# A change to a kernel

A Trainium2 kernel in raw Bass. Each change is traced through the code before it is run; then its result is given, and at the end why.

## The inputs

From the reference program:

~~~python
D_MODEL = 2048
BATCH = 1
SEQ = 256
DEPTH = 2
HEAD_DIM = 64
DIFF_HEADS = 8
DIFF_QK = 2 * DIFF_HEADS * HEAD_DIM
DIFF_V_DIM = 2 * HEAD_DIM
DIFF_V = DIFF_HEADS * DIFF_V_DIM
Q_BLOCK = 128
SWA_Q_HEADS = 16
SWA_KV_HEADS = 2
SWA_GROUP = SWA_Q_HEADS // SWA_KV_HEADS
SWA_WINDOW = 128
SWA_BLOCK = 128
SWA_Q = SWA_Q_HEADS * HEAD_DIM
SWA_KV = SWA_KV_HEADS * HEAD_DIM
EVEN_SPLITS = [DIFF_QK, DIFF_QK, DIFF_V, SWA_Q, SWA_KV, SWA_KV]
EVEN_IN = sum(EVEN_SPLITS)
MIX_WIDTH = DIFF_V + SWA_Q
LRU_WIDTH = D_MODEL
LRU_BLOCKS = 8
LRU_BLOCK_DIM = LRU_WIDTH // LRU_BLOCKS
CONV_WIDTH = 4
LRU_C = 8.0
D_FF = 4 * D_MODEL
N_EVEN = (DEPTH + 1) // 2
N_ODD = DEPTH // 2
EPS = 1e-6
DEPTH_2 = 1
ATTN_WIDTH = D_MODEL // 2
SSM_WIDTH = D_MODEL - ATTN_WIDTH
HEAD_DIM_2 = 128
N_HEADS = ATTN_WIDTH // HEAD_DIM_2
ROT_DIM = HEAD_DIM_2 // 4
ROPE_THETA = 500000.0
DILATED_PATTERNS = ((128, 1), (512, 4), (2048, 16))
ATT_BLOCK = 128
SSM_GROUP = 16
SSM_STATE = 64
DT_MIN = 1e-3
def setup_inputs(seed=0):
    out = dict(first_inputs(seed))
    for name, value in second_inputs(seed + 1).items():
        if name != "x":
            out[name + "_2"] = value
    return out
def setup_inputs(seed=0):
    import zlib
    import numpy as np
    out = dict(_drawn_inputs(seed))
    spreads = {}
    factors = {'even_sinks': 3.428,
     'odd_gate_b': 8.0,
     'norm1_g_2': 8.0,
     'a_re_2': 64.0,
     'a_im_2': 57.04,
     'log_dt_2': 64.0,
     'b_re_2': 64.0,
     'b_im_2': 64.0,
     'c_re_2': 64.0,
     'c_im_2': 64.0,
     'b_glu_2': 28.19,
     'norm2_g_2': 7.657,
     'final_g_2': 7.766}
    for name, (base, spread) in spreads.items():
        noise = np.random.default_rng([zlib.crc32(name.encode()), seed]).standard_normal(out[name].shape)
        drawn = base * np.exp(spread * noise) if base else spread * noise
        out[name] = __import__('jax').numpy.asarray(drawn.astype(out[name].dtype))
    for name, factor in factors.items():
        out[name] = (out[name] * factor).astype(out[name].dtype)
    return out
~~~

## The kernel

This version passes the check below. Parts that the changes do not touch are left out, as marked.

~~~python
from collections import namedtuple
from contextlib import ExitStack, contextmanager
import math
import numpy as np
import concourse.bass as bass
# ... lines 6 to 11 stand in the diff
P = 128
SEQ = 256
M = SEQ // P
D = 2048
KT = D // P
CH = 512
# ... lines 18 to 32 left out
C_ARE, C_AIM, C_LDT = 256, 288, 320
# ... lines 34 to 37 left out
SEMAPHORES = {
    "x_loaded0": "the first quarter of x's columns is in SBUF",
# ... lines 40 to 42 left out
    "loaded": "the identity and the first norm's gain are in SBUF (16 a DMA)",
    "rows_loaded": "the parameters that are turned are in SBUF (16 a DMA)",
    "params_loaded": "the other parameters are in SBUF (16 a DMA)",
    "masks_loaded": "the dilated attention's mask and counts are in SBUF",
# ... lines 47 to 53 left out
    "zeros_ready": "ht_h's first two tiles are zero",
    "rows_ready": "dt's rows stand beside the other parameters' rows",
    "eps_ready": "eps_col and guard are written",
    "params_turned": "the parameters are turned in PSUM",
    "col_ready": "the turned parameters, and exp(log dt), are in SBUF",
    "hi_ready": "scalar: the hi part of a unit is written",
    "lo_ready": "vector: the lo part of a unit is written, its slot of the ring is free",
    "unit_used": "tensor: the products with a unit are done, its hi and lo slots are free",
    "half_used": "tensor: the products of a chunk's first token tile are done",
    "half_free_act": "scalar has read a chunk's first token tile out of PSUM",
    "half_free_dve": "vector has read a chunk's first token tile out of PSUM",
    "psum_free_act": "scalar has read a chunk out of its PSUM pair",
    "psum_free_dve": "vector has read a chunk out of its PSUM pair",
    "staged": "vector: a chunk is staged for its turn (squared, gelu or rotary applied)",
# ... lines 68 to 73 stand in the diff
    "tot_ready": "vector: the tokens' sums of squares are added up",
    "root_ready": "scalar: root of the mean square + eps",
    "rs_ready": "vector: its reciprocal, the stage's rms factors",
    "gain_loaded0": "an even chunk of a gain is on all partitions (16 a chunk)",
    "gain_loaded1": "the same for an odd chunk",
    "gain_used": "vector: it is multiplied in",
    "x_ready": "vector: a chunk of the residual stream (of a token tile, in a lead with a norm) is up to date",
    "end_added": "vector: the first half of the last chunk's second token tile is added to x",
    "out_ready_dve": "vector: a chunk of the last two of a token tile is normed",
    "out_ready_act": "scalar: a chunk of the first two",
# ... lines 84 to 88 left out
    "a_qk_hi": "scalar: the hi parts of a pair of heads' q, and of its k in two blocks of a diagonal",
    "a_qk_lo": "vector: their lo parts",
    "a_scores": "tensor: scores of an item of the first layer's attention",
    "a_biased": "vector: scaled, masked, and their maximum is taken; their banks are free",
    "a_exp": "scalar: exp and its sums",
    "a_probs": "vector: the difference of a pair's probabilities, or 1 / sum with the sink",
    "a_scaled": "scalar: a window item's probabilities times 1 / sum",
    "a_turned": "tensor: the probabilities are turned in PSUM",
    "a_copied": "vector: and copied to SBUF",
    "a_mixed": "tensor: the product with v is in PSUM",
    "a_out": "scalar: and in SBUF",
    "o_root": "scalar: roots of the mean squares of some heads",
    "o_normed": "vector: these heads' outputs are normed",
    "o_turned": "tensor: and turned in PSUM",
    "o_hi": "scalar: their hi part",
    "o_lo": "vector: their lo part",
    "w_hi": "scalar: the hi part of two tiles of the window attention",
# ... lines 106 to 110 left out
    "gated": "gpsimd: input gate times xc of a part",
    "gate_free": "scalar: a gate of a part is out of PSUM",
# ... lines 113 to 116 left out
    "lru_driven": "vector: sqrt(1 - a^2) times the gated input of a part",
    "lru_scanned": "vector: the scan of a part",
    "lru_z": "vector: the scan times the y branch",
    "b_raw_loaded": "S5's B is in SBUF",
    "s5_dt": "scalar: exp(log dt)",
    "s5_asked": "gpsimd: the arguments of S5's exp and sin, and |lambda|^2",
    "s5_given": "scalar: their exp and sin",
    "s5_recip": "vector: 1 / |lambda|^2",
    "c_loaded": "a group's C is in SBUF (64 a group)",
    "b_padded": "gpsimd: a group's B and a B at their places among zeros",
    "b_turned": "tensor: these and C are turned in PSUM",
    "b_copied": "scalar: the turned B and a B are in SBUF",
    "c_copied": "scalar: the turned C is in SBUF",
    "c_scaled": "gpsimd: and C a",
    "k0_ready": "tensor: C B of a group is in PSUM",
    "k0_copied": "scalar: and in SBUF",
# ... lines 133 to 135 left out
    "rot_stored": "a group's rotations are",
    "b_zeroed": "gpsimd: b_w and decays are zero",
    "decayed": "scalar: a group's decays are in decays, zero at each state's first place",
    "b_loaded": "a group's B is back in SBUF (128 a group)",
    "cw_loaded": "a group's C is (16 a group)",
    "rot_loaded0": "an even group's rotations are (16 a group)",
    "rot_loaded1": "an odd group's rotations are (16 a group)",
# ... lines 143 to 145 left out
    "bu_summed": "vector: and its two parts are added up",
    "scanned": "vector: a group's scans",
    "rot_used": "vector: they are turned forth, the rotations are read",
# ... lines 149 to 155 left out
    "y_hi": "scalar: the hi part of two tiles of it",
    "y_lo": "vector: the lo part",
    "gate_ready": "scalar: the tanh of the glu's gate, of two tiles",
    "z_ready": "vector: four times the gate times gelu(y)",
    "z_hi": "scalar: the hi part of two tiles of that",
    "z_lo": "vector: the lo part",
    "d_scores": "tensor: scores of an item of the dilated attention",
    "d_biased": "vector: scaled, masked, and their maximum; the bank is free",
    "d_exp": "scalar: exp",
    "d_probs": "vector: times the counts, summed, 1 / sum",
    "d_scaled": "scalar: times 1 / sum",
# ... lines 167 to 177 left out
TILES = ((0, 0), (1, 0), (0, 1), (1, 1), (2, 0), (2, 1), (3, 0), (3, 1))
# ... lines 179 to 183 left out
    def add(self, name, k=1):
        self.n[name] = self.n.get(name, 0) + k
        return self.at(name)
    def any(self, name, back=0):
        return self.n.get(name, 0) > back
    def at(self, name, back=0):
        value = self.n.get(name, 0) - back
        return value if self.turn is None or not self.stride.get(name) else self.turn * self.stride[name] + value
    @contextmanager
    def loop(self, turn, trips, **stride):
        before = dict(self.n)
# ... lines 195 to 201 left out
def build(nc, i, out):
# ... lines 203 to 213 left out
    with ExitStack() as ctx:
        base = 18688
        K = 1024
        def at(name, offset, shape, dt=F32):
            return nc.alloc_sbuf_tensor_at(name, [P] + shape, dt, offset=base + int(offset * K))
# ... lines 219 to 224 left out
        xres, acc = at("xres", 128, [M, D]), at("acc", 144, [M, D])
        stg, tmp = at("stg", 160, [M, CH]), at("tmp", 164, [M, CH])
# ... lines 227 to 238 left out
        v_swa, k_swa = at("v_swa", 189, [M, P]), at("k_swa", 190, [2, SEQ])
        prow = at("prow", 190, [3, P])
        o_diff, junk = at("o_diff", 192, [M, 1024]), at("junk", 200, [P])
        qk0, v0 = at("qk0", 96, [24, SEQ]), at("v0", 120, [M, 1024])
# ... lines 243 to 247 left out
        qk2, v2, u2 = at("qk2", 96, [16, SEQ]), at("v2", 112, [M, 1024]), at("u2", 120, [8, SEQ])
# ... lines 249 to 258 left out
        h_re, t_1, t_2, g_re = (s5_v[:, j].rearrange("p (j n) -> p j n", j=4) for j in range(4))
        g_im, h_im = at("g_im", 187.5, [4, HALF])[:], at("h_im", 189.5, [4, HALF])[:]
        decays = at("decays", 200, [4, HALF])
        b_w, c_w = at("b_w", 177, [4, 2, P]), at("c_w", 185, [5, P])
# ... lines 263 to 268 stand in the diff
        turn_ps = ctx.enter_context(nc.psum_tensor("turn_ps", [P, 4, SEQ], F32))
        misc_ps = ctx.enter_context(nc.psum_tensor("misc_ps", [P, 2, CH], F32))
        scratch_b = nc.dram_tensor("scratch_b", (8, P, 4 * P), F32).ap()
        scratch_c = nc.dram_tensor("scratch_c", (8, P, 5 * P), F32).ap()
        scratch_r = nc.dram_tensor("scratch_r", (8, P, 8 * HALF), F32).ap()
        sems = {name: ctx.enter_context(nc.semaphore(name)) for name in SEMAPHORES}
# ... lines 275 to 283 left out
        ITEMS = [(pr, m) for pr in range(4) for m in range(M)]
# ... lines 285 to 292 left out
        def pairs(ap):
            return ap.rearrange("p k (two n) -> p k n two", two=2)
        def natural(ap):
            return ap.rearrange("p k (n two) -> p k n two", two=2)
# ... lines 297 to 300 left out
        HEADS = ([("window", pr, m) for pr in range(8) for m in range(M)]
                 + [("diff", pr, m) for pr in range(8) for m in range(M)])
# ... lines 303 to 325 left out
        def roots(a, e):
            return stat[:, SUB:SUB + 16].rearrange("p (m h) -> p m h", m=M)[:, :, a:e]
        class Program:
            BANKS = ((turn_ps[:].rearrange("p (a two) s -> p a (two s)", two=2), pair[0][:]), (pair[1][:], misc_ps[:]))
            TURNED = ("copy", "relu2", "gelu", "rope", "up", "kv")
            BY = {"kv": "psum_free_act", "copy": "psum_free_act", "relu2": "psum_free_act", "gelu": "psum_free_act",
                  "rope": "psum_free_act", "tokens": "psum_free_act", "silu": "psum_free_act",
                  "sum": "psum_free_dve", "first": "psum_free_dve", "up": "psum_free_dve", "add": "psum_free_dve", "set": "psum_free_dve", "into": "psum_free_dve"}
            STAGED = {"kv": "psum_free_act", "copy": "psum_free_act", "up": "psum_free_dve",
# ... lines 335 to 340 left out
                    with self.T.loop(turn, trips, **stride):
                        yield turn
            def nothing(self, *_, **__):
                pass
# ... lines 345 to 350 stand in the diff
                return 4 if prev.kind == "rope" or prev.kind == "gelu" == kind else min(3, units - 2)
            def lead_psum(self, k):
                if k % 3 == 0:
# ... lines 354 to 361 left out
            HALF = {"psum_free_act": "half_free_act", "psum_free_dve": "half_free_dve"}
# ... lines 363 to 365 left out
        class Sync(Program):
# ... lines 367 to 375 left out
            def params(self, step):
                if step == 0:
                    for dst, src in (
# ... lines 379 to 390 left out
                    ):
                        self.eng.dma_start(dst, src).then_inc(sems["rows_loaded"], 16)
                    return
                for dst, src in (
# ... lines 395 to 403 left out
                ):
                    self.eng.dma_start(dst, src).then_inc(sems["params_loaded"], 16)
            def unit(self, src, width=CH):
# ... lines 407 to 410 left out
                self.eng.dma_start(dst, src).then_inc(sems[f"raw{u % RAW_SLOTS}"], 16)
                self.T.add("unit")
            def chunk(self, kind, w, units=8, width=CH, lead=None, slot=None, prep=None, order=None, **_):
                src, t0, col0 = w
                if lead and lead.kind == "post":
                    self.T.add("x_ready", len(TILES))
                cols = slice(col0, col0 + width) if isinstance(col0, int) else bass.ds(col0, width)
                for j in range(units):
# ... lines 419 to 423 left out
                    tiles = slice(t0 + k, t0 + k + each) if isinstance(t0, int) else bass.ds(t0 + k, each)
                    self.unit(src[:, tiles, cols], width)
# ... lines 426 to 506 left out
            def final(self):
# ... lines 508 to 514 left out
                self.eng.wait_ge(sems["stored"], 16 * 4 * M)
        class Scalar(Program):
            unsquared = None
            def setup(self):
# ... lines 519 to 524 left out
                nc.scalar.activation(col[:, 0:32], misc_ps[:, 0, 0:32], ACT.Copy).then_inc(sems["col_ready"], 1)
# ... lines 526 to 537 left out
            def conv(self):
# ... lines 539 to 545 left out
                nc.scalar.activation(hi[:, r], raw[:, slot], ACT.Copy).then_inc(sems["hi_ready"], 1)
                T.add("unit")
            def evac(self, kind, ps, m, dst=None, width=CH):
                T, by = self.T, self.BY[kind]
# ... lines 550 to 553 left out
                if by == "psum_free_act":
# ... lines 555 to 572 left out
                    a.then_inc(sems[by if m else self.HALF[by]], 1)
                if m == 0:
                    return
                if kind == "gelu":
                    self.eng.wait_ge(sems[by], T.at(by))
                    nc.scalar.activation(tmp[:], stg[:], ACT.Square).then_inc(sems["gelu_a"], 1)
# ... lines 579 to 587 left out
            def square_sums(self, n):
                self.eng.wait_ge(sems["psum_free_dve"], self.T.at("psum_free_dve"))
                self.eng.wait_ge(sems["squared"], self.T.at("squared"))
                for m in range(M):
                    a = nc.scalar.activation(stg[:, m], acc[:, m, n * CH:(n + 1) * CH], ACT.Square,
# ... lines 593 to 595 left out
            def split(self, to):
# ... lines 597 to 600 left out
                    self.eng.wait_ge(sems["split_done"], T.at("split_done"))
# ... lines 602 to 606 left out
                elif to[0] == "lru":
                    pass
                elif to[0] in ("plain", "halves"):
                    self.eng.wait_ge(sems["turned"], T.at("turned"))
                    if to[0] == "plain":
                        a = nc.scalar.activation(to[1], turn_ps[:], ACT.Copy)
                    else:
                        a = nc.scalar.activation(to[1].rearrange("p k (two n) -> p k two n", two=2),
                                                 turn_ps[:].rearrange("p k (n two) -> p k two n", two=2), ACT.Copy)
                    a.then_inc(sems["split_done"], 1)
                    if to[0] == "halves" and not self.paired:
                        self.eng.wait_ge(sems["split_done"], T.at("split_done", -1))
                        self.pair_up(0)
                elif to[0] is not None:
                    self.eng.wait_ge(sems["turned"], T.at("turned"))
                    nc.scalar.activation(to[0], turn_ps[:], ACT.Copy).then_inc(sems["split_hi"], 1)
                    T.add("split_hi")
# ... lines 624 to 632 left out
            def split_conv(self, to):
                T, done = self.T, "conv_done" if to[0] == "conv" else "lru_z"
                self.eng.wait_ge(sems[done], T.add(done))
                nc.scalar.activation(ht_h[:, to[1]:to[1] + 4], conv_o[:], ACT.Copy, scale=1.0 if to[0] == "conv" else 0.5
                                     ).then_inc(sems["split_hi"], 1)
                T.add("split_hi")
            def chunk(self, kind, w, units=8, width=CH, prev=None, lead=None, to=None, dst=None, n=0, ss=True,
                      more=False, final=False, gate=None, lru=None, constant=False, slot=None, slot1=None, prep=None, bank=0,
                      stage=None, tail=False, parts=(), xlead=None, order=None, **_):
                T, ps = self.T, pair[bank]
                T.add("pe", units)
# ... lines 644 to 650 left out
                else:
                    at = self.turn_slot(prev, units, kind)
                    for j in range(units - AHEAD + 1 if tail else units):
                        if j == units - 1 and kind != "flip":
# ... lines 655 to 674 left out
                        if j == (0 if units == 4 else 1) and self.unsquared is not None:
# ... lines 676 to 679 left out
                        if j == (4 if units == 8 else 1) and stage is not None and n < NCH - 1:
                            for k in ((0, 1) if n == 0 else (n + 1,)):
                                name, l = STAGES[stage]
                                self.load_gain(4 * stage + k, i[name][l, k * CH:(k + 1) * CH])
# ... lines 684 to 690 stand in the diff
                        if j == 3 and prev and prev.kind == "flip":
                            self.flip_hi(prev)
                        if prev and (prev.to[0], j) in (("conv", at + 3), ("lru", at + 2)):
                            self.split_conv(prev.to)
# ... lines 695 to 698 left out
                        if j in (1, 2) and gate is not None:
                            self.gate(gate, j - 1)
# ... lines 701 to 712 left out
                    return
                if final:
                    return
                if kind in self.TURNED:
# ... lines 717 to 722 stand in the diff
                self.eng.wait_ge(sems["split_done"], T.at("split_done"))
                for half, banks in enumerate(self.BANKS[prev.width % 2]):
                    a = nc.scalar.activation(halves[:, half], banks[:, :, SEQ:2 * SEQ], ACT.Copy)
                a.then_inc(sems["flip_read"], 1)
            def flip_hi(self, prev):
                T = self.T
                self.eng.wait_ge(sems["staged"], T.add("staged"))
                nc.scalar.activation(prev.to[0], stg[:].rearrange("p m (f s) -> p (m f) s", s=SEQ), ACT.Copy
                                     ).then_inc(sems["split_hi"], 1)
                T.add("split_hi")
                T.add("split_done")
            def load_gain(self, q, src):
# ... lines 735 to 738 left out
                nc.scalar.dma_start(gains[q % 2], src.partition_broadcast(P)).then_inc(sems[f"gain_loaded{q % 2}"], 16)
# ... lines 740 to 783 left out
            def out_square(self, m):
                T, free = self.T, ("half_free_dve", "psum_free_dve")[m]
                self.eng.wait_ge(sems[free], T.at(free))
                self.eng.wait_ge(sems["squared"], T.at("squared"))
                nc.scalar.activation(stg[:, m], acc[:, m, 3 * CH:4 * CH], ACT.Square, accum_out=st(SS + 4 * m + 3)
                                     ).then_inc(sems["squared"], 1)
                T.add("squared")
            def x_square(self, half, m):
                T, w = self.T, 2 * CH
                self.eng.wait_ge(sems["x_ready"], T.n["x_base"] + TILES.index((2 * half + 1, m)) + 1)
                self.eng.wait_ge(sems["squared"], T.at("squared"))
                nc.scalar.activation(stg[:].rearrange("p m n -> p (m n)"), xres[:, m, half * w:(half + 1) * w], ACT.Square,
                                     accum_out=st(SSX + 4 * m + half)).then_inc(sems["squared"], 1)
                T.add("squared")
            def part_square(self, p):
                self.eng.wait_ge(sems["psum_free_dve"], self.T.at("psum_free_dve"))
                self.eng.wait_ge(sems["squared"], self.T.at("squared"))
                for m in range(M):
                    a = nc.scalar.activation(stg[:, m], xres[:, m, p * CH:(p + 1) * CH], ACT.Square,
# ... lines 803 to 805 left out
            def late_hi(self, lead, p, plain=False):
                T, src = self.T, self.late_psum(p, plain)
                for h in range(2):
                    self.eng.wait_ge(sems["turned"], T.add("turned"))
                    for k in range(2):
                        t = 4 * p + 2 * h + k
                        c = lead.gain_col + t
                        a = nc.scalar.activation(lead.x_hi[:, t], src[h][:, k], ACT.Copy, scale=col[:, c:c + 1])
                    a.then_inc(sems["split_hi"], 1)
                    T.add("split_hi")
# ... lines 816 to 821 left out
            def tile_hi(self, lead, p, m):
                T, src, tok = self.T, self.lead_psum(TILES.index((p, m))), slice(m * P, (m + 1) * P)
                for h in range(2):
# ... lines 825 to 829 left out
                    a.then_inc(sems["split_hi"], 1)
# ... lines 831 to 837 left out
            def first_hi(self, lead, n):
                T, src = self.T, self.part_psum(n)
                self.eng.wait_ge(sems["turned"], T.add("turned"))
                for k in range(4):
# ... lines 842 to 844 left out
                    if k % 2:
                        a.then_inc(sems["split_hi"], 1)
# ... lines 847 to 871 left out
            def gate(self, c, g):
# ... lines 873 to 927 left out
                    self.eng.wait_ge(sems["split_done"], self.T.at("split_done"))
# ... lines 929 to 984 left out
            def prepare(self, g, j):
                if j == 3 and g < 8:
# ... lines 987 to 992 left out
                    for ri in range(2):
                        turned = pair[1][:, 1, ri * P:(ri + 1) * P].rearrange("p (j h q) -> p j h q", h=2, q=16)
                        to = c_out[:, ri].rearrange("p (j h q) -> p j h q", h=2, q=16)
                        for h in range(2):
                            half = slice(64 * h, 64 * h + 64)
# ... lines 998 to 1017 left out
                    self.eng.wait_ge(sems["split_done"], self.T.at("split_done"))
# ... lines 1019 to 1065 left out
            def y_hi(self, n):
                tiles = slice(2 * Y_ORDER[n], 2 * Y_ORDER[n] + 2)
                self.eng.wait_ge(sems["y_gelu"], (1, 1, 2, 3)[n])
                nc.scalar.activation(natural(yt_h[:, tiles]), pairs(u2[:, tiles]), ACT.Copy).then_inc(sems["y_hi"], 1)
# ... lines 1070 to 1079 left out
            def glu_gate(self, half):
                self.eng.wait_ge(sems["unit_used"], self.glu_base + 4 * half + 4)
# ... lines 1082 to 1112 left out
            def final(self):
                T = self.T
                for m in range(M):
# ... lines 1116 to 1130 left out
                    for n in range(2):
                        y = acc[:, m, n * CH:(n + 1) * CH]
                        nc.scalar.activation(y, y, ACT.Copy, scale=st(RS + m)).then_inc(sems["out_ready_act"], 1)
                self.eng.wait_ge(sems["out_ready_act"], 4)
                nc.scalar.dma_start(out_v[:, 1, CH:2 * CH], acc[:, 1, CH:2 * CH]).then_inc(sems["stored"], 16)
        class Vector(Program):
# ... lines 1137 to 1153 left out
            def conv(self):
# ... lines 1155 to 1159 left out
                nc.vector.tensor_tensor(lo[:, r], raw[:, slot], hi[:, r].bitcast(F32),
                                        ALU.subtract).then_inc(sems["lo_ready"], 1)
                T.add("unit")
            def evac(self, kind, ps, m, dst=None, width=CH, pe=None):
                T, by = self.T, self.BY[kind]
                if m == 0:
                    self.half_chunk(kind)
                else:
                    T.add(by)
                if by == "psum_free_act":
                    if m == 0:
                        return
                    if kind == "relu2":
                        self.eng.wait_ge(sems[by], T.at(by))
                        nc.vector.tensor_tensor(stg[:], stg[:], stg[:], ALU.mult).then_inc(sems["staged"], 1)
                        T.add("staged")
                    elif kind == "gelu":
                        self.eng.wait_ge(sems["gelu_a"], T.add("gelu_a"))
                        nc.vector.scalar_tensor_tensor(tmp[:], tmp[:], GELU_1 / GELU_3, stg[:], ALU.add, ALU.mult
                                                       ).then_inc(sems["gelu_b"], 1)
                        T.add("gelu_b")
                    elif kind == "rope":
                        self.rope()
                    return
                if m == 0:
                    if kind == "up":
# ... lines 1186 to 1189 left out
                if kind == "up":
                    a = nc.vector.scalar_tensor_tensor(stg[:, m], ps[:, m], st(RS + m), stg[:, m], ALU.mult, ALU.mult)
                elif kind == "first":
                    a = nc.vector.tensor_scalar(dst[:, m], ps[:, m], st(RS2 + m), None, ALU.mult)
                elif kind == "sum":
                    a = nc.vector.scalar_tensor_tensor(dst[:, m], ps[:, m], st(RS2 + m), dst[:, m], ALU.mult, ALU.add)
                elif kind == "set":
# ... lines 1197 to 1199 left out
                a.then_inc(sems[by if m else self.HALF[by]], 1)
            def gelu_finish(self):
                T = self.T
                self.eng.wait_ge(sems["gelu_a"], T.add("gelu_a"))
                nc.vector.scalar_tensor_tensor(stg[:], tmp[:], 1.0, stg[:], ALU.add, ALU.mult).then_inc(sems["staged"], 1)
                T.add("staged")
            def rope(self):
                self.eng.wait_ge(sems["psum_free_act"], self.T.at("psum_free_act"))
                heads = stg[:].rearrange("p m (h d) -> p m h d", d=P)
                x1, x2 = heads[:, :, :, 0:16], heads[:, :, :, 16:32]
                q = tmp[:].rearrange("p m n -> p (m n)")[:, 0:512].rearrange("p (a m h d) -> p a m h d", a=4, m=M, h=4)
                for a, (xx, t) in enumerate(((x1, K_COS), (x2, K_SIN), (x2, K_COS), (x1, K_SIN))):
                    c = small[:, t:t + 32].rearrange("p (m d) -> p m d", m=M).unsqueeze(2).to_broadcast([P, M, 4, 16])
# ... lines 1213 to 1215 left out
                nc.vector.tensor_tensor(x1, q[:, 0], q[:, 1], ALU.subtract)
# ... lines 1217 to 1219 left out
            def split(self, to):
# ... lines 1221 to 1237 left out
                    a = nc.vector.tensor_copy(to[1], turn_ps[:, 0:to[1].shape[1]])
                else:
                    self.eng.wait_ge(sems["split_hi"], T.add("split_hi"))
# ... lines 1241 to 1246 stand in the diff
                for half, banks in enumerate(self.BANKS[prev.width % 2]):
                    a = nc.vector.tensor_tensor(sums[:, half], banks[:, :, 0:SEQ], sums[:, half], ALU.add)
                a.then_inc(sems["summed"], 1)
                T.add("summed")
            def flip_square(self, prev):
                T = self.T
                self.eng.wait_ge(sems["summed"], T.at("summed"))
                nc.vector.scalar_tensor_tensor(stg[:], stg[:], 0.0, stg[:], ALU.max, ALU.mult).then_inc(sems["staged"], 1)
                T.add("staged")
            def flip_lo(self, prev):
                T = self.T
                self.eng.wait_ge(sems["split_hi"], T.add("split_hi"))
                nc.vector.tensor_tensor(prev.to[1], stg[:].rearrange("p m (f s) -> p (m f) s", s=SEQ),
                                        prev.to[0].bitcast(F32), ALU.subtract).then_inc(sems["split_done"], 1)
# ... lines 1261 to 1279 left out
            def split_conv(self, to):
                T, kind, t0 = self.T, *to
                self.eng.wait_ge(sems["split_hi"], T.add("split_hi"))
                to_l, to_h = ht_l[:, t0:t0 + 4], ht_h[:, t0:t0 + 4].bitcast(F32)
                if kind == "conv":
                    a = nc.vector.tensor_tensor(to_l, conv_o[:], to_h, ALU.subtract)
                else:
                    a = nc.vector.scalar_tensor_tensor(to_l, conv_o[:], 0.5, to_h, ALU.mult, ALU.subtract)
                a.then_inc(sems["split_done"], 1)
            def chunk(self, kind, w, units=8, width=CH, prev=None, lead=None, to=None, dst=None, n=0, ss=True,
                      more=False, final=False, gate=None, lru=None, constant=False, slot=None, slot1=None, bank=0,
                      stage=None, tail=False, parts=(), xlead=None, order=None, **_):
                T, ps = self.T, pair[bank]
                T.add("pe", units)
# ... lines 1294 to 1300 left out
                else:
                    at = self.turn_slot(prev, units, kind)
                    for j in range(units - AHEAD + 1 if tail else units):
                        if j == units - 1 and kind != "flip":
# ... lines 1305 to 1309 left out
                        if lead and j == units - 3:
# ... lines 1311 to 1315 left out
                            self.heads_at(slot1 + j)
                        if order and j >= WINDOW_AT:
                            self.split_window(j - WINDOW_AT)
                        if j == 2 and final and n:
# ... lines 1320 to 1326 stand in the diff
                        if prev and prev.to[0] == "conv" and j in (at + 1, at + 2):
                            self.conv_tap(prev.to[1], j - at)
                        if prev and (prev.to[0], j) in (("conv", at + 3), ("lru", at + 2)):
                            self.split_conv(prev.to)
# ... lines 1331 to 1364 left out
            def post_lead(self, lead):
# ... lines 1366 to 1395 left out
                halves = st(SSX, 8).rearrange("p (m n) -> p m n", m=M)[:, :, 0:2]
                nc.vector.tensor_reduce(st(TOT, M), halves, AX_X, ALU.add).then_inc(sems["tot_ready"], 1)
# ... lines 1398 to 1400 left out
                nc.vector.reciprocal(st(RS, M), st(ROOT, M)).then_inc(sems["rs_ready"], 1)
                self.eng.wait_ge(sems["rs_ready"], T.add("rs_ready"))
                nc.vector.tensor_tensor(st(RS2, M), st(RS, M), st(RS, M), ALU.mult).then_inc(sems["dve_step"], 1)
# ... lines 1404 to 1415 left out
            def apply_gain(self, n):
# ... lines 1417 to 1419 left out
                nc.vector.tensor_tensor(acc[:, :, cols], acc[:, :, cols], gains[n % 2].unsqueeze(1).to_broadcast([P, M, CH]),
# ... lines 1421 to 1430 left out
            def tile_lo(self, lead, p, m):
                T, src, tok = self.T, self.lead_psum(TILES.index((p, m))), slice(m * P, (m + 1) * P)
                T.add("turned", 2)
                for h in range(2):
                    self.eng.wait_ge(sems["split_hi"], T.add("split_hi"))
# ... lines 1436 to 1440 left out
                    a.then_inc(sems["split_done"], 1)
# ... lines 1442 to 1463 left out
            def late_lo(self, lead, p, plain=False):
                T, src = self.T, self.late_psum(p, plain)
                T.add("turned", 2)
                for h in range(2):
                    self.eng.wait_ge(sems["split_hi"], T.add("split_hi"))
# ... lines 1469 to 1473 left out
                    a.then_inc(sems["split_done"], 1)
                    T.add("split_done")
            def first_lo(self, lead, n):
                T, src = self.T, Scalar.part_psum(self, n)
                T.add("turned")
                for k in range(4):
                    t = 4 * n + k
                    c = lead.gain_col + t
                    if k % 2 == 0:
                        self.eng.wait_ge(sems["split_hi"], T.add("split_hi"))
# ... lines 1484 to 1486 left out
                        a.then_inc(sems["split_done"], 1)
# ... lines 1488 to 1571 left out
            def pair_lo(self, p):
# ... lines 1573 to 1575 left out
                for s, k in enumerate(keys):
                    half = slice(64 * s, 64 * s + 64)
# ... lines 1578 to 1639 left out
            def split_window(self, n):
                t = 8 + 2 * n
                self.eng.wait_ge(sems["w_hi"], n + 1)
                nc.vector.tensor_tensor(xt_l[:, t:t + 2], qk0[:, 16 + 2 * n:18 + 2 * n],
                                        xt_h[:, t:t + 2].bitcast(F32), ALU.subtract).then_inc(sems["w_lo"], 1)
# ... lines 1645 to 1721 left out
            def add_parts(self, g):
                self.eng.wait_ge(sems["bu_used"], g + 1)
                nc.vector.tensor_tensor(t_1, t_1, t_2, ALU.add)
                nc.vector.tensor_tensor(g_im, g_im, g_re, ALU.subtract).then_inc(sems["bu_summed"], 1)
            def scan(self, g):
                self.eng.wait_ge(sems["bu_summed"], g + 1)
                self.eng.wait_ge(sems["decayed"], g + 1)
                for src, dst in ((t_1, t_2), (g_im, g_re)):
                    src, dst, by = (ap.rearrange("p j n -> p (j n)") for ap in (src, dst, decays[:]))
# ... lines 1731 to 1760 left out
            def y_lo(self, n):
                tiles = slice(2 * Y_ORDER[n], 2 * Y_ORDER[n] + 2)
                self.eng.wait_ge(sems["y_hi"], n + 1)
                nc.vector.tensor_tensor(natural(yt_l[:, tiles]), pairs(u2[:, tiles]),
                                        natural(yt_h[:, tiles]).bitcast(F32), ALU.subtract).then_inc(sems["y_lo"], 1)
# ... lines 1766 to 1775 left out
            def glu_product(self, n):
                half = n // 2
                if n % 2 == 0:
                    self.eng.wait_ge(sems["gate_ready"], half + 1)
                else:
                    self.eng.wait_ge(sems["psum_free_act"], self.gate_base + half + 1)
# ... lines 1782 to 1791 left out
            def item_bias(self, k):
# ... lines 1793 to 1800 left out
                src = misc_ps[:, b].rearrange("p (s c) -> p s c", s=2)[:, :, 0:keys]
# ... lines 1802 to 1829 left out
            def item_lo(self, k):
# ... lines 1831 to 1833 left out
                nc.vector.tensor_tensor(xt_l[:, t:t + 2, tok], turn_ps[:, 2:4, 0:P],
                                        xt_h[:, t:t + 2, tok].bitcast(F32), ALU.subtract).then_inc(sems["d_lo"], 1)
            def gained(self, n):
                T, cols = self.T, slice(n * CH, (n + 1) * CH)
                self.eng.wait_ge(sems["psum_free_dve"], T.at("psum_free_dve"))
                self.eng.wait_ge(sems[f"gain_loaded{n % 2}"], T.add(f"gain_loaded{n % 2}", 16))
                nc.vector.tensor_tensor(acc[:, :, cols], xres[:, :, cols],
                                        gains[n % 2].unsqueeze(1).to_broadcast([P, M, CH]), ALU.mult
                                        ).then_inc(sems["gain_used"], 1)
                T.add("gain_used")
            def final(self):
# ... lines 1845 to 1848 left out
                for m in range(M):
                    if m:
                        _, ps, _, dst, _, pe = self.unread
                        self.eng.wait_ge(sems["unit_used"], pe)
                        for half, told in enumerate(("end_added", "psum_free_dve")):
                            cols = slice(half * SEQ, half * SEQ + SEQ)
                            nc.vector.tensor_tensor(dst[:, m, cols], ps[:, m, cols], dst[:, m, cols], ALU.add
                                                    ).then_inc(sems[told], 1)
                        T.add("psum_free_dve")
# ... lines 1858 to 1868 left out
        class Tensor(Program):
# ... lines 1870 to 1907 left out
            def pair_free(self):
                T, last = self.T, self.last_by
                for name in ("psum_free_act", "psum_free_dve"):
                    if name == last:
                        self.eng.wait_ge(sems[self.HALF[name]], T.at(self.HALF[name]))
                    elif T.any(name):
# ... lines 1914 to 1918 left out
            def turn(self, prev):
                self.eng.wait_ge(sems[self.STAGED[prev.kind]], self.T.at(self.STAGED[prev.kind]))
                self.eng.wait_ge(sems["split_done"], self.T.at("split_done"))
                tiles = prev.to[2] if len(prev.to) > 2 else 4
                for k in range(tiles):
                    for m in range(M):
                        a = nc.tensor.transpose(turn_ps[:, k, m * P:(m + 1) * P], stg[:, m, k * P:(k + 1) * P],
# ... lines 1926 to 1929 left out
            def chunk(self, kind, w, x=None, units=8, width=CH, prev=None, lead=None, to=None, n=0, x_tiles=None,
                      slot=None, slot1=None, prep=None, bank=0, ready=None, tail=False, final=False, parts=(), order=None, **_):
                T, ps = self.T, pair[bank]
                if kind == "flip":
                    return self.flip_chunk(x, prev, to, n, units)
# ... lines 1935 to 1940 stand in the diff
                    self.pair_free()
                if prep == 8:
                    self.eng.wait_ge(sems["k0_copied"], 8)
                post = lead is not None and lead.kind == "post"
                if lead and lead.kind == "first":
                    self.lead_first(lead)
                at = self.turn_slot(prev, units, kind)
                head = 4 if post or units == 4 and tail else 1 if lead and lead.kind == "first" else 2
                end = 4 if tail else 2
                groups = [range(head)] + [range(j, j + 1) for j in range(head, units - end)]
                if head < units:
                    groups.append(range(units - end, units))
                for group in groups:
                    whole = len(group) == 1
                    for m in range(1 if whole else M):
                        if m and 0 in group:
                            self.other_half_free()
                        for j in group:
                            if j == at and m == 0:
                                self.turn(prev)
                            if j == units - end and m == 0 and prev and kind in ("add", "set", "into", "sum", "first"):
                                self.eng.wait_ge(sems["split_done"], T.at("split_done"))
# ... lines 1963 to 1968 left out
                            elif m == 0 and lead:
                                self.lead_wait(lead, j)
                            if tail and not final and (m, j) == (1, units - 1):
                                self.turn_tile(0)
                            self.part_wait(ready, j, m)
                            self.unit(x, ps, self.tile(x_tiles, width, order[j] if order else j), j == 0, j == units - 1, width,
# ... lines 1975 to 2005 left out
            def flip_chunk(self, x, prev, to, n, units):
# ... lines 2007 to 2013 left out
                self.eng.wait_ge(sems["split_done"], self.settled)
                at = self.turn_slot(prev, units, "flip")
                for j in range(units):
# ... lines 2017 to 2022 left out
                    for part in ((0, 1), (2, 3)) if j == 0 else ((0, 1, 2, 3),):
                        for k in range(KU):
                            t, s = KU * j + k, j == 0 and k == 0
                            for f in part:
# ... lines 2027 to 2029 left out
                                nc.tensor.matmul(ps, h[:, k, cols], xt_hl[:, t].rearrange("p two s -> p (two s)"), start=s,
                                                 stop=False)
                        for k in range(KU):
                            t, e = KU * j + k, j == units - 1 and k == KU - 1
# ... lines 2034 to 2047 left out
                self.eng.wait_ge(sems["split_done"], self.T.n["lead_base"] + before + j % 2 + 1)
            def turn_x(self, p):
# ... lines 2050 to 2052 left out
                self.eng.wait_ge(sems["psum_free_dve"], T.at("psum_free_dve"))
                if p == 3:
                    self.eng.wait_ge(sems["split_done"], T.n["lead_base"] + 2)
# ... lines 2056 to 2067 left out
                self.eng.wait_ge(sems["split_done"], T.n["lead_base"] + 2 * p)
# ... lines 2069 to 2082 left out
                self.eng.wait_ge(sems["split_done"], T.n["lead_base"] + (2 * k - 4 if k >= 3 else 0))
# ... lines 2084 to 2096 left out
                    self.eng.wait_ge(sems["split_done"], self.T.n["lead_base"] + 1 + j)
# ... lines 2098 to 2116 left out
                    self.eng.wait_ge(sems["split_done"], T.n["lead_base"] + 2 * (n - 1))
# ... lines 2118 to 2127 left out
                self.eng.wait_ge(sems["split_done"], T.at("split_done"))
# ... lines 2129 to 2167 left out
            def head_turn(self, k):
# ... lines 2169 to 2175 left out
                src, heads = (scores, 2) if kind == "window" else (probs, 1)
# ... lines 2177 to 2207 left out
                    self.eng.wait_ge(sems["split_done"], self.T.at("split_done"))
# ... lines 2209 to 2292 left out
                    self.eng.wait_ge(sems["split_done"], self.T.at("split_done"))
# ... lines 2294 to 2305 left out
                    self.eng.wait_ge(sems["split_done"], self.T.at("split_done"))
# ... lines 2307 to 2355 left out
        class Pool(Program):
# ... lines 2357 to 2373 left out
            def s5_params(self, step):
# ... lines 2375 to 2383 left out
                are, aim = col[:, C_ARE:C_ARE + 32], col[:, C_AIM:C_AIM + 32]
# ... lines 2385 to 2469 left out
            def prepare(self, g):
# ... lines 2471 to 2511 left out
                nc.gpsimd.tensor_tensor(cb, cb, t2, ALU.subtract).then_inc(sems["c_scaled"], 1)
# ... lines 2513 to 2564 left out
        def model(e):
# ... lines 2566 to 2585 left out
                e.chunk("add", (w_even_out, 0, n * CH), x=XT, x_tiles=(0, 2, 4, 6), units=4, dst=acc_cols(n), n=n,
                        more=n < NCH - 1, slot1=OUT_DIFF + 4 * n, ready="diff" if n == 0 else None, stage=0,
                        tail=n == NCH - 1)
            mlp_stage(e, 0, Lead("post", C_PRE_MLP, 4, *XT))
            prev = None
            for c in range(4):
                prev = e.chunk("copy", (w_odd_in, 0, D + c * CH), x=XT, prev=prev, to=("conv", 4 * c), constant=c == 1,
                               lead=Lead("post", C_PRE_MIX + KT, 4, *XT) if c == 0 else None,
                               gate=c - 2 if c >= 2 else None)
                if c:
                    e.gates(c - 1)
            for c in range(4):
                prev = e.chunk("gelu", (w_odd_in, 0, c * CH), x=XT, prev=prev, to=("lru", 4 * c),
                               gate=c + 2 if c < 2 else None, lru=c)
# ... lines 2600 to 2674 left out
~~~

## The check

Each version is built for the chip and then run in the instruction-level simulator with its race detector on. The run must end, and the outputs must be finite and agree with the reference within bounds. A version can fail by a data race, a semaphore race, a deadlock, NaN or inf, wrong values, a read of memory that it has not written, or a refusal by the build. The simulator fills memory that was never written with NaN and refuses most reads of bytes that still belong to an earlier tile. The race detector takes semaphore waits and drains, with what follows from them, as order. Queue order serves between TensorE's matmuls and transposes, except in the row-tile case below; on another engine it does not order a compute instruction's write after an earlier compute instruction's read, whatever the distance. It also counts as data races, when nothing orders them, two engines on one PSUM bank and 32-partition quadrant, reads included; two matmuls from different row tiles of one tiling mode into one bank and quadrant; and two Pool instructions in which different Q7 cores both read or both write the same 16 partitions, the cores being counted from each operand's start partition. A wait on an engine's compute instruction covers its earlier compute instructions. Most reads of SBUF or PSUM bytes last written under another tensor's name are refused, padding included.

## Change 1, to the kernel above

~~~diff
--- before.py
+++ after.py
@@ -6,6 +6,8 @@
 from concourse import mybir
 F32 = mybir.dt.float32
 F32R = mybir.dt.float32r
+BF16 = mybir.dt.bfloat16
+U16 = mybir.dt.uint16
 ALU = mybir.AluOpType
 ACT = mybir.ActivationFunctionType
 AX_X = mybir.AxisListType.X
@@ -68,6 +70,9 @@
     "turned": "tensor: a staged chunk, or a part of x, is turned in PSUM",
     "split_hi": "scalar: the hi part of turned features is written",
     "split_done": "vector: their lo part too (or scalar: they are copied), the turned PSUM is free",
+    "up_parted": "vector: the upper and the lower two bytes of gate times up stand apart",
+    "up_turned": "their transposes are in SBUF (16 a chunk)",
+    "up_joined": "vector: and stand side by side again",
     "flip_read": "scalar: the right halves of a chunk that comes out turned are in stg",
     "summed": "vector: the two halves of a chunk that comes out turned are added up, its four banks are free",
     "squared": "scalar: sums of squares of a chunk, or of a token tile of it, are written, tmp is free",
@@ -263,6 +268,9 @@
         u_pair = at("u_pair", 181, [4, 2, HALF])
         states = [h_re, h_im]
         glu_z = [at("glu_z0", 192, [4, SEQ]), at("glu_z1", 196, [4, SEQ])]
+        stg_two, planes, planes_bf = at("stg_two", 160, [M, CH, 2], U16), at("planes", 176, [2, M, CH], U16), at("planes_bf", 176, [4 * CH], BF16)
+        turned_bf, turned_two = at("turned_bf", 180, [16, P], BF16), at("turned_two", 180, [2, M, 4, P], U16)
+        joined, joined_two = at("joined", 184, [4, SEQ]), at("joined_two", 184, [4, M, P, 2], U16)
         yt_h, yt_l = at("yt_h", 144, [8, SEQ], F32R), at("yt_l", 152, [8, SEQ], F32R)
         assert base + int(205.5 * K) <= 229344
         pair = [ctx.enter_context(nc.psum_tensor(f"pair{k}", [P, M, CH], F32)) for k in range(2)]
@@ -345,6 +353,8 @@
             setup = params = chunk = gates = s5_params = glu = final = mix_at = heads_at = prepare = nothing
             def turn_slot(self, prev, units, kind):
                 if prev is None or prev.kind == "flip":
+                    return -1
+                if prev.kind == "up" and isinstance(self, Tensor):
                     return -1
                 if prev.to[0] == "conv":
                     return 2
@@ -684,7 +694,12 @@
                         if j == 3 and final and n < NCH - 1:
                             for k in ((0, 1) if n == 0 else (n + 1,)):
                                 self.load_gain(16 + k, i["final_g_2"][k * CH:(k + 1) * CH])
-                        if j == at:
+                        if prev and prev.kind == "up":
+                            if j == 2:
+                                self.up_turn()
+                            if j == (6 if units == 8 else 4):
+                                self.up_hi(prev)
+                        elif j == at:
                             self.split(prev.to)
                         if j == 0 and prev and prev.kind == "flip":
                             self.flip_read(prev)
@@ -717,6 +732,15 @@
                     return Pending(kind, ps, to, width)
                 if kind in ("add", "set", "sum", "first") and ss:
                     self.unsquared = n
+            def up_turn(self):
+                self.eng.wait_ge(sems["up_parted"], self.T.add("up_parted"))
+                nc.scalar.dma_start_transpose(turned_bf[:], planes_bf[:]).then_inc(sems["up_turned"], 16)
+            def up_hi(self, prev):
+                T = self.T
+                self.eng.wait_ge(sems["up_joined"], T.add("up_joined"))
+                nc.scalar.activation(prev.to[0], joined[:], ACT.Copy).then_inc(sems["split_hi"], 1)
+                T.add("split_hi")
+                T.add("split_done")
             def flip_read(self, prev):
                 T, halves = self.T, stg[:].rearrange("p m (f s) -> p m f s", s=SEQ)
                 self.eng.wait_ge(sems["unit_used"], self.flip_pe)
@@ -1241,6 +1265,26 @@
                     a = nc.vector.tensor_tensor(to[1], turn_ps[:], to[0].bitcast(F32), ALU.subtract)
                 a.then_inc(sems["split_done"], 1)
                 T.add("split_done")
+            def up_part(self):
+                T = self.T
+                self.eng.wait_ge(sems["psum_free_dve"], T.at("psum_free_dve"))
+                for half in range(2):
+                    a = nc.vector.tensor_copy(planes[:, half], stg_two[:, :, :, half])
+                a.then_inc(sems["up_parted"], 1)
+                T.add("up_parted")
+            def up_join(self):
+                T = self.T
+                self.eng.wait_ge(sems["up_turned"], T.add("up_turned", 16))
+                for half in range(2):
+                    a = nc.vector.tensor_copy(joined_two[:, :, :, :, half].rearrange("p k m t -> p m k t"), turned_two[:, half])
+                a.then_inc(sems["up_joined"], 1)
+                T.add("up_joined")
+            def up_lo(self, prev):
+                T = self.T
+                self.eng.wait_ge(sems["split_hi"], T.add("split_hi"))
+                nc.vector.tensor_tensor(prev.to[1], joined[:], prev.to[0].bitcast(F32), ALU.subtract
+                                        ).then_inc(sems["split_done"], 1)
+                T.add("split_done")
             def flip_sum(self, prev):
                 T, sums = self.T, stg[:].rearrange("p m (f s) -> p m f s", s=SEQ)
                 self.eng.wait_ge(sems["flip_read"], T.at("summed") + 1)
@@ -1320,7 +1364,14 @@
                             self.gained(n - 1)
                         if j == (0 if units == 4 else 3) and stage is not None and n:
                             self.apply_gain(n - 1)
-                        if j == at:
+                        if prev and prev.kind == "up":
+                            if j == 0:
+                                self.up_part()
+                            if j == (5 if units == 8 else 3):
+                                self.up_join()
+                            if j == (6 if units == 8 else 4):
+                                self.up_lo(prev)
+                        elif j == at:
                             self.split(prev.to)
                         if prev and prev.kind == "flip" and j in (1, 2, 4):
                             {1: self.flip_sum, 2: self.flip_square, 4: self.flip_lo}[j](prev)
@@ -1935,6 +1986,8 @@
                 if prev and prev.kind == "flip":
                     T.add("split_done")
                     self.eng.wait_ge(sems["summed"], T.at("summed", 1))
+                if prev and prev.kind == "up":
+                    T.add("split_done")
                 if bank:
                     self.eng.wait_ge(sems["psum_free_act"], T.at("psum_free_act", 1))
                 else:
~~~

### Trace

1. The diff, hunk by hunk.
- Adds BF16 and U16.
- Adds semaphores up_parted, up_turned, up_joined.
- Adds names at K offsets: stg_two (160, over stg), planes and planes_bf (both 176, 4 KiB), turned_bf and turned_two (both 180, 4 KiB), joined and joined_two (both 184, 4 KiB).
- turn_slot returns -1 on Tensor when prev.kind is "up".
- Scalar.chunk: after an "up" chunk, up_turn at j 2 and up_hi at j 6 (or 4) replace split.
- Scalar.up_turn: a transposing DMA from planes_bf to turned_bf. Scalar.up_hi: joined to prev.to[0], increments split_hi.
- Vector.up_part, up_join, up_lo: two U16 copies stg_two to planes, two copies turned_two to joined_two, and a subtract into prev.to[1] that increments split_done.
- Vector.chunk: these run at j 0, j 5 (or 3), j 6 (or 4).
- Tensor.chunk: one T.add("split_done") when prev is "up".

2. Shapes and space. planes is [P, 2, 2, 512] U16 = 2048 elements = 4096 bytes, 176 K to 180 K; planes_bf is 2048 BF16, the same bytes. turned_bf is 16 × 128 × 2 = 4096 bytes, 180 K to 184 K; turned_two is 2·2·4·128 × 2 = 4096 bytes. joined is 4 × 256 × 4 = 4096 bytes, 184 K to 188 K; joined_two is 4·2·128·2 × 2 = 4096 bytes. All end below the 205.5 K of the assert. Three more semaphores are taken from the 256 on the core, of which some are reserved.

3. Legality of the new instructions. The copies are SBUF to SBUF, U16 to U16. `stg_two[:, :, :, half]` has three free dims with step 2; the rearranged joined_two slice has three free dims (m, k, t), matching `turned_two[:, half]`. Offsets of one U16 element are aligned to the element size. The Trainium skill, "VectorE: DVE Perf Modes", says integers are converted to fp32 and are exact below 2^24, so 16-bit values pass unchanged. The Trainium skill, "DMA: Bandwidth & Descriptors", asks of a transposing DMA an SP or ACT queue, an SBUF destination, a 2-byte dtype, partitions in multiples of 16 and 32-byte alignment. The queue is ACT, the dtype BF16, 128 partitions, and 18688 + 180 × 1024 = 203008 = 32 × 6344. Whether the builder takes a [128, 2048] source into a [128, 16, 128] destination is not decided by any printed line.

4. Values, if every read is granted. Block b = half·8 + m·4 + k of planes covers features k·128.. of token tile m; its transpose lands in turned_bf[:, b], which is turned_two[:, half, m, k]. joined_two[p, k, m, t, half] is byte pair half of joined[p, k, m·128 + t]. That is what turn_ps[:, k, m·P + t] held, so the layout is right.

5. Removed blocks and counts. `turn(prev)` goes on Tensor, with its waits on psum_free_dve and split_done and its increment of turned (lines 1926 to 1929 are left out). Scalar.split goes with its wait on turned and its T.add of split_hi; up_hi adds split_hi and split_done, up_lo adds split_hi through its wait and split_done, Tensor adds split_done at the chunk's start. One increment of each semaphore happens per "up" chunk, as before. Where Scalar and Vector add to "turned" is partly left out (lines 597 to 600, 1221 to 1237); it sits inside split if printed `T.at("turned")` follows it, and split is skipped together with turn. No mismatch is shown.

6. Waits, first "up" chunk followed by an 8-unit chunk. Vector j 0: waits psum_free_dve, copies, up_parted = 1. Scalar j 2: waits up_parted ≥ 1, DMA, up_turned = 16. Vector j 5: waits 16, up_joined = 1. Scalar j 6: waits 1, split_hi +1. Vector j 6: waits that split_hi, split_done +1. The chain points forward only. Trip n gives n, 16n, n. One transposing DMA is in flight at a time, since the next one waits on up_parted n+1, issued on Vector behind the wait on up_turned 16n. Tensor counts split_done early: `wait_ge(split_done, T.at("split_done"))` at j == units - end = 6 for "add"-like kinds now needs up_lo at Vector j 6, which needs no unit 6 product in the printed lines. For a 4-unit or tail chunk j would stop short of 4 or 6; the calls with kind "up" are in lines 2513 to 2564, left out.

7. Reuse across trips. Trip 2's write of planes against trip 1's DMA read: Vector waited on up_turned 16 in up_join, which closes it. Trip 2's DMA write of turned against trip 1's up_join reads: up_parted 2 is raised by a later Vector instruction and covers them. Trip 2's write of joined against up_hi of trip 1: up_lo waited on split_hi. Against up_lo of trip 1: trip 2's up_part waits on psum_free_dve of a later Vector evac, which covers it. The next write of stg on Scalar (silu) against up_part's read: formerly ordered through turned; the waits in evac, lines 550 to 572, are left out. A race there is possible but comes after up_part has run.

8. Who writes each new name before its first read? The bytes at 160 K are last written by `scalar_tensor_tensor(stg[:, m], ps[:, m], st(RS + m), stg[:, m], ...)` in Vector.evac, kind "up", under the name stg. The first new instruction, `tensor_copy(planes[:, half], stg_two[:, :, :, half])`, reads them under the name stg_two, a separate tensor made by its own `at("stg_two", 160, ...)`. No line writes stg_two. The kernel's own reinterpretations, such as `hi[:, r].bitcast(F32)`, keep the tensor's name; this one does not. The check refuses most reads of bytes last written under another tensor's name. The read happens at Vector j 0 of the first chunk after an "up" chunk, on every schedule.

9. The same fault repeats down the chain. The DMA reads planes_bf, written as planes. up_join reads turned_two, written as turned_bf. up_hi and up_lo read joined, written as joined_two. Each would be refused in turn.

10. Overlap with others. 176 K to 188 K also holds b_w (177), u_pair (181), c_w (185) and g_im (187.5). Whether these are live during an "up" stage depends on left-out lines; any harm would follow the first write of planes, which belongs to the instruction that already reads stg_two.

11. Weighing. A refusal by the build would come earliest, but the operands meet the stated rules and only the builder's handling of the transposing DMA's shapes is open. At run time the first new instruction, up_part's copy, reads stg's bytes as stg_two; this is certain on every schedule. Its write of planes could race with an earlier user of 176 K, and the stg reuse of step 7 could race later; both are only possible. The forecast is a refused read of another tensor's bytes in the first up_part.

Verdict before the run: it reads memory that it has not written, or goes out of bounds (chance of passing: 4 in 100).

### Result

The version read memory that it had not written, or went out of bounds.

~~~text
RuntimeError: Attempt to read data for sbuf tensor stg_two_115 (id: 72) accessed memory that's potentially conflicting with
  - stg_57 (line 223, 
~~~

## Trying a fix

Steps 8 and 9 found it: `stg_two_115` is up_part's source, `stg_57` the tensor whose writes hold those bytes. Line 223 is the `return` of `at`, counting change 1's five added lines; the message is cut there. One tensor per region, with bitcast views, must replace all four aliases.

~~~diff
--- before.py
+++ after.py
@@ -269,7 +269,9 @@
         states = [h_re, h_im]
         glu_z = [at("glu_z0", 192, [4, SEQ]), at("glu_z1", 196, [4, SEQ])]
-        stg_two, planes, planes_bf = at("stg_two", 160, [M, CH, 2], U16), at("planes", 176, [2, M, CH], U16), at("planes_bf", 176, [4 * CH], BF16)
-        turned_bf, turned_two = at("turned_bf", 180, [16, P], BF16), at("turned_two", 180, [2, M, 4, P], U16)
-        joined, joined_two = at("joined", 184, [4, SEQ]), at("joined_two", 184, [4, M, P, 2], U16)
+        planes, turned_bf, joined = at("planes", 176, [2, M, CH], U16), at("turned_bf", 180, [16, P], BF16), at("joined", 184, [4, SEQ])
+        stg_two = stg[:].bitcast(U16).rearrange("p m (n two) -> p m n two", two=2)
+        planes_bf = planes[:].rearrange("p h m n -> p (h m n)").bitcast(BF16)
+        turned_two = turned_bf[:].bitcast(U16).rearrange("p (h m k) t -> p h m k t", h=2, m=M)
+        joined_two = joined[:].bitcast(U16).rearrange("p k (m t two) -> p k m t two", m=M, two=2)
         yt_h, yt_l = at("yt_h", 144, [8, SEQ], F32R), at("yt_l", 152, [8, SEQ], F32R)
         assert base + int(205.5 * K) <= 229344
~~~

Every read now goes through the tensor that was written, at the same addresses and in the same element order, so the refusal should go. The main new risk is that bitcast from F32 to U16 must double the last dimension, while the printed uses keep the element size. The transposing DMA's shapes, users of 176 K to 188 K in left-out lines, and the later split_done remain untested behind the first fault. Chance of passing: 52 in 100.

The patched version produced NaN or inf.

~~~text
NonfiniteError: planes_115 has 520 nan elements, 0.1983642578125%
~~~

### A second try, on top of the first

The run shows that the refused read is gone and that a second fault, which it hid, now shows. planes holds 128 × 2048 = 262144 elements, and 520 of them are 0.198 percent. Half are the lower two bytes of an F32, near arbitrary bits. As BF16, 2 × 127 of 65536 such patterns are NaN, which predicts about 508 in 131072. up_part writes them as U16; the only printed read as a float is up_turn's DMA through planes_bf, likely the one reported. Change 1's BF16 typing of that view set it off, not the values of gate times up. The DMA only moves raw bits, so its source and destination have to carry the integer type that both copies already use. Splitting into BF16 numbers instead would need three planes to keep 24 bits.

~~~diff
--- before.py
+++ after.py
@@ -269,8 +269,8 @@
         states = [h_re, h_im]
         glu_z = [at("glu_z0", 192, [4, SEQ]), at("glu_z1", 196, [4, SEQ])]
-        planes, turned_bf, joined = at("planes", 176, [2, M, CH], U16), at("turned_bf", 180, [16, P], BF16), at("joined", 184, [4, SEQ])
+        planes, turned_bf, joined = at("planes", 176, [2, M, CH], U16), at("turned_bf", 180, [16, P], U16), at("joined", 184, [4, SEQ])
         stg_two = stg[:].bitcast(U16).rearrange("p m (n two) -> p m n two", two=2)
-        planes_bf = planes[:].rearrange("p h m n -> p (h m n)").bitcast(BF16)
-        turned_two = turned_bf[:].bitcast(U16).rearrange("p (h m k) t -> p h m k t", h=2, m=M)
+        planes_bf = planes[:].rearrange("p h m n -> p (h m n)")
+        turned_two = turned_bf[:].rearrange("p (h m k) t -> p h m k t", h=2, m=M)
         joined_two = joined[:].bitcast(U16).rearrange("p k (m t two) -> p k m t two", m=M, two=2)
         yt_h, yt_l = at("yt_h", 144, [8, SEQ], F32R), at("yt_l", 152, [8, SEQ], F32R)
~~~

Integers have no NaN pattern, and the F32 halves are joined again before any arithmetic, so real NaN in the result would still be caught. Addresses, shapes and counts stay. The largest risk is the builder: the Trainium skill, "DMA: Bandwidth & Descriptors", names bf16 and fp16 as the 2-byte types of the transpose, and U16 may be refused. Left-out users of 176 K to 188 K and a wait that closes a cycle are the other risks. Chance of passing: 56 in 100.

The patched version passed the check.

The two patched runs bear out both causes: views of the written tensors end the refusal, and U16 on both sides of the DMA ends the NaN report. Both tries only quiet the check: they change the names and types under which bytes are read, not what the program does. The same bytes move under the same waits, so it gives up no part of the change and adds no order. BF16 is left without a printed use. The joined and turned views were not tested alone, and the patched version was not run on a chip.

## Why change 1 failed

Two rules of the simulator decide the case. The first is in the check's description: most reads of bytes last written under another tensor's name are refused, even at the same address, while a `bitcast` view keeps the tensor's name. The second is inferred from the second and third runs: data that a DMA such as `up_turn`'s reads as a float must not be NaN in that type. The message names `planes` but no instruction. The lower half of a finite F32 is not a number by itself and may be a NaN pattern.

Before the change neither rule was touched. Tensor's `turn` read `stg` under its own name and in F32, the type in which Vector's evac had written it, and its transposes carried whole values.

Only the checker objects to the first read: the code puts both names at one address, and the wait on psum_free_dve orders the copy behind the writer. The transposing DMA was not run on a chip, in either type.

The trace in hindsight. Step 8 decided the first run. Step 3 miscounts one operand: `stg_two[:, :, :, half]` has two free dims (M and CH), not three, and nothing turned on it. Step 3 also weighed BF16 as a legal type of the DMA, but not what the lower two bytes mean when they are read in it; that was the second fault.

Step 3's doubt on the [128, 2048] to [128, 16, 128] transpose is settled: the patched version, with the same shapes in U16, built and ran. Step 9's three further name mismatches were not reached before the first try removed all of them. Steps 5, 6, 7 and 10 rested in part on left-out lines (the "turned" counts, the "up" calls, Scalar's evac waits, liveness at 176 K to 188 K). The patched version keeps the same waits, j slots and offsets, so in the simulator those doubts did not materialise. Step 7 was wrong to leave the `stg` reuse race open: Scalar's `up_turn` waits on up_parted at j 2, before the same chunk's evac can write `stg`, and that orders the write behind up_part's reads.

To carry over. When a change adds a second `at(...)` tensor at an existing offset to view the same bytes in another dtype, check that the bytes of every read under the new name were last written under that name; the checker accepts a `bitcast` view of the written tensor and refuses most reads through the alias. Then check the type of each read as well: pieces of a float's bits should travel as integers, because as floats they can be NaN.
